# Decoder forward pass with MLA, S5, cross-attention and gated FFN blocks

A Trainium2 kernel in Tile, and a series of changes to it. Each change is traced through the code, then its result is given.

The kernel keeps the activations of 512 prompt and 64 sample tokens in SBUF as `X`, and a projection takes both operands split into a high and a low F32R part and issues three matmul passes into `psum` tiles of two banks each. `s5_params` returns a list `pieces` that computes the S5 tables and stores them in the DRAM tiles `F`, `WIN`, `T`, `WOUT` and `TAB`. `s5_mixer` is a software pipeline: iteration `i` projects block `i + 1`, forms state inputs for block `i`, scans block `i - 1`, forms outputs for block `i - 2` and applies the GELU to block `i - 3`. TensorE runs the matmuls, ScalarE, VectorE and GpSimd do the elementwise work, and the sync queue issues the DMAs. The order between engines comes from tracked reads and writes of each tile, and a pool slot is reused only after all accesses to its former tile.

## The inputs

The reference program's inputs, by name, type and shape:

~~~text
x_prompt: float32 [1, 512, 1024]
x_sample: float32 [1, 64, 1024]
cache_mla_latent: float32 [1, 1, 256, 256]
cache_mla_krope: float32 [1, 1, 256, 32]
state_conv: float32 [1, 1, 2, 512]
state_ssm_re: float32 [1, 1, 64, 64]
state_ssm_im: float32 [1, 1, 64, 64]
cache_mem_k: float32 [2, 1, 256, 4, 256]
cache_mem_v: float32 [2, 1, 256, 4, 256]
mem_prompt: float32 [1, 256, 1024]
ln_ffn1: float32 [2, 1024]
w_ffn1_gu: float32 [2, 1024, 5632]
w_ffn1_down: float32 [2, 2816, 1024]
ln_mix: float32 [2, 1024]
w_in_even: float32 [1, 1024, 2080]
q_norm: float32 [1, 256]
kv_norm: float32 [1, 256]
w_uq: float32 [1, 256, 768]
w_ukv: float32 [1, 256, 1024]
conv_w: float32 [1, 3, 512]
w_out_even: float32 [1, 1024, 1024]
w_in_odd: float32 [1, 1024, 1024]
ssm_a_re: float32 [1, 64, 64]
ssm_a_im: float32 [1, 64, 64]
ssm_b_re: float32 [1, 64, 64, 16]
ssm_b_im: float32 [1, 64, 64, 16]
ssm_c_re: float32 [1, 64, 16, 64]
ssm_c_im: float32 [1, 64, 16, 64]
ssm_log_dt: float32 [1, 64]
ssm_d: float32 [1, 1024]
w_glu: float32 [1, 1024, 2048]
ln_cross: float32 [2, 1024]
ln_mem: float32 [2, 1024]
w_xq: float32 [2, 1024, 1024]
w_xk: float32 [2, 1024, 1024]
w_xv: float32 [2, 1024, 1024]
w_xo: float32 [2, 1024, 1024]
ln_ffn2: float32 [2, 1024]
w_ffn2_gu: float32 [2, 1024, 5632]
w_ffn2_down: float32 [2, 2816, 1024]
ln_final: float32 [1024]
~~~

## The kernel

This version passes the check below. Parts that the changes do not touch are left out, as marked.

~~~python
import math
from contextlib import ExitStack
import numpy as np
import concourse.bass as bass
import concourse.tile as tile
from concourse import mybir
from concourse.masks import make_identity
F32 = mybir.dt.float32
F32R = mybir.dt.float32r
I32 = mybir.dt.int32
AF = mybir.ActivationFunctionType
ALU = mybir.AluOpType
AX = mybir.AxisListType
D = 1024
KT = 8
NP_ = 512
NS = 64
NT = 576
HF = 288
FF = 2816
NJ = 22
PARTS = ((0, 8), (8, 8), (16, 6))
PAST = 256
MEM = 256
EPS = 1e-6
JC = 74
SG = 64
SCALE_MLA = 96.0 ** -0.5
SCALE_X = 1.0 / 16.0
VEC = {}
# ... lines 31 to 35 left out
NVEC = _off
WG = 1024
class Kernel:
    def __init__(self, ctx, tc, a, o, upto=None, dbg=None):
        self.ctx, self.tc, self.nc, self.a, self.o = ctx, tc, tc.nc, a, o
        self.only, self.dbg = upto, dbg
        self.steps = []
        self.later = []
        self.bg = []
    def pool(self, name, bufs=1, **kw):
        return self.ctx.enter_context(self.tc.tile_pool(name=name, bufs=bufs, **kw))
    def ps(self, name="ps"):
        return self.psum.tile([128, 2, 512], F32, tag="ps", name=name)
    def tmp(self, tag, n=NT):
        return self.tmps.tile([128, 592], F32, tag=tag, name=tag)[:, :n]
    def phase_pool(self, st, name, bufs=1):
        st.setdefault("pools", []).append(self.tc.tile_pool(name=name, bufs=bufs))
        return st["pools"][-1].__enter__()
    @staticmethod
    def phase_end(st):
        for p in reversed(st.pop("pools")):
            p.__exit__(None, None, None)
    def operand(self, st):
        st["hh"] = self.hhl.tile([128, KT, NT], F32R, tag="hh", name="hh")
        st["hl"] = self.hhl.tile([128, KT, NT], F32R, tag="hl", name="hl")
    def vec(self, name, i, rows=slice(0, 128)):
        off, _ = VEC[name]
        return self.vecs[rows, off + i:off + i + 1]
    @staticmethod
    def h2(ap):
        return ap.rearrange("p (h n) -> p h n", h=2)
    def mm3(self, out, wh, wl, xh, xl, start, stop):
        mm = self.nc.tensor.matmul
        mm(out, wh, xh, start=start, stop=False)
        mm(out, wh, xl, start=False, stop=False)
        mm(out, wl, xh, start=False, stop=stop)
    def hi(self, out, in_, scale=None):
        if scale is None:
            self.nc.scalar.activation(out, in_, AF.Copy)
        else:
            self.nc.scalar.activation(out, in_, AF.Copy, scale=scale)
    def lo(self, out, in_, hi, scale=None):
        if scale is None:
            self.nc.vector.tensor_tensor(out, in_, hi.bitcast(F32), op=ALU.subtract)
        else:
            self.nc.vector.scalar_tensor_tensor(out, in_, scale, hi.bitcast(F32), op0=ALU.mult, op1=ALU.subtract)
    def step(self, fn, *granules):
        self.steps.append((fn, granules))
    def run_steps(self):
# ... lines 85 to 88 left out
        LD, LP = 3, 2
        def issue(i):
            ap = gran[i]() if callable(gran[i]) else gran[i]
            p, n = ap.shape
            t = self.wraw.tile([128, WG], F32, tag="wraw", name="wraw")
            nc.sync.dma_start(t[:p, :n], ap)
            raw[i] = (t, p, n)
        def prep(i):
            t, p, n = raw.pop(i)
            h = self.wgt.tile([128, WG], F32R, tag="wh", name="wh")
            l = self.wgt.tile([128, WG], F32R, tag="wl", name="wl")
            self.hi(h[:p, :n], t[:p, :n])
            self.lo(l[:p, :n], t[:p, :n], h[:p, :n])
            hl[i] = (h, l)
# ... lines 103 to 119 left out
        self.steps = []
    def defer(self, fn, n=2):
        self.later.append([n, fn])
    def tick(self):
        for e in self.later:
            e[0] -= 1
        ready = [e for e in self.later if e[0] < 0]
        self.later = [e for e in self.later if e[0] >= 0]
        for _, fn in ready:
            fn()
    def proj(self, ps, w, xh, xl, kt, M=128, n=HF, first=True, last=True, k0=0):
        wh, wl = w
        mm = self.nc.tensor.matmul
        passes = ((wh, xh), (wh, xl), (wl, xh))
        for k in range(kt):
            for pi, (ww, xx) in enumerate(passes):
                for h in range(2):
                    mm(ps[:M, h, :n], ww[:, k * M:(k + 1) * M], xx[:, k0 + k, h * n:(h + 1) * n],
                       start=first and k == 0 and pi == 0, stop=last and k == kt - 1 and pi == 2)
    def finalize(self, f, gain):
        nc = self.nc
        if f == 0:
            self.xh = self.xhl.tile([128, KT, NT], F32R, tag="xh", name="xh")
            self.xl = self.xhl.tile([128, KT, NT], F32R, tag="xl", name="xl")
            self.acc = self.one.tile([128, NT], F32, tag="acc", name="acc")
# ... lines 145 to 149 left out
        else:
            sq = self.small.tile([128, NT], F32, tag="sq", name="sq")
# ... lines 152 to 164 left out
    def stats_bcast(self, acc, inv_n, tag="R"):
        nc = self.nc
        ps = self.ps("ps_st")
        for h in range(2):
            nc.tensor.matmul(ps[:, h, :HF], inv_n, acc[:, h * HF:(h + 1) * HF], start=True, stop=True)
        v = self.tmp("ta")
        nc.vector.tensor_scalar(self.h2(v), ps[:, :, :HF], EPS, None, op0=ALU.add)
        R = self.one.tile([128, NT], F32, tag=tag, name=tag)
        self.rsqrt(v, R, lambda nm: self.tmp({"na": "tb", "nb": "tc"}[nm]))
        return R
    def stats_tok(self, acc, inv_n, mul):
# ... lines 176 to 180 left out
        v = self.small.tile([128, 5], F32, tag="tkv", name="tkv")
# ... lines 182 to 184 left out
        out = self.small.tile([128, 5], F32, tag="tko", name="tko")
        self.rsqrt(v, out, lambda nm: self.small.tile([128, 5], F32, tag="tk" + nm, name="tk" + nm))
# ... lines 187 to 214 left out
            def gate(w, j, first):
                ps = st["pg"] = self.ps("ps_g")
                self.proj(ps, w, self.xh, self.xl, KT)
                if first:
                    st["R"] = self.stats_bcast(self.acc, self.ones)
                t = self.tmp("ta")
                nc.vector.tensor_tensor(self.h2(t), ps[:, :, :HF], self.h2(st["R"]), op=ALU.mult)
                s = st["s"] = self.tmp("tb")
                nc.scalar.activation(s, t, AF.Silu)
# ... lines 224 to 234 left out
            def down(w, f, nj, last):
                ps = self.ps("ps_d")
                self.proj(ps, w, st["hh"], st["hl"], nj)
                x = self.X[:, f]
                nc.vector.scalar_tensor_tensor(self.h2(x), ps[:, :, :HF], 0.5, self.h2(x), op0=ALU.mult, op1=ALU.add)
                if last and gain_next is None:
                    self.final_tile(f)
                elif last:
                    self.finalize(f, gain_next)
# ... lines 244 to 250 left out
    def out_proj(self, w, gain_next, names=("hh", "hl"), st=None):
        nc = self.nc
        def one(wt, f):
            ps = self.ps("ps_o")
            self.proj(ps, wt, st["hh"], st["hl"], KT)
            x = self.X[:, f]
            nc.vector.tensor_tensor(self.h2(x), ps[:, :, :HF], self.h2(x), op=ALU.add)
            self.finalize(f, gain_next)
        for f in range(KT):
            self.step(lambda wt, f=f: one(wt, f), w[f])
    def even_mixer(self, gain_next):
        nc, a, o = self.nc, self.a, self.o
        V, S_, P_ = nc.vector, nc.scalar, nc.gpsimd
        st = {}
        NK = NT + PAST
        def begin(w):
            pl = st["pool"] = self.phase_pool(st, "mla")
            st["stage"] = self.phase_pool(st, "mlas", 5)
            t = lambda n, shape, dt=F32R: st.__setitem__(n, pl.tile(shape, dt, name=n))
# ... lines 270 to 285 left out
        def cq(w, i):
# ... lines 287 to 296 left out
            if i == 1:
                st["rq"] = self.stats_tok(st["accq"], self.ones_l, SCALE_MLA)
                st["nrq"] = self.small.tile([128, 5], F32, tag="nrq", name="nrq")
                V.tensor_scalar(st["nrq"], st["rq"], -1.0, None, op0=ALU.mult)
        def ckv(w, i):
            ps = self.ps("ps_k")
            self.proj(ps, w, self.xh, self.xl, KT)
            t = st[f"ckv{i}"] = self.tmp("td")
            V.tensor_tensor(self.h2(t), ps[:, :, :HF], self.h2(st["R"]), op=ALU.mult)
            self.sumsq(st, "acck", t, i)
        def kr(w):
            ps = self.ps("ps_r")
            self.proj(ps, w, self.xh, self.xl, KT)
            R = self.stats_bcast(st["acck"], self.ones_l, tag="R2")
# ... lines 311 to 335 left out
        def lat_out():
            for i in range(5):
# ... lines 338 to 342 left out
                so = st["stage"].tile([128, 288], F32, tag="so", name="so")
                S_.activation(so[:m], ps[:m, 0, :288], AF.Copy)
                dl, dk = (o["lat_p"][i * 128:(i + 1) * 128], o["kr_p"][i * 128:(i + 1) * 128]) if i < 4 else (o["lat_s"], o["kr_s"])
                def store(so=so, m=m, dl=dl, dk=dk):
                    nc.sync.dma_start(dl, so[:m, :256])
                    nc.sync.dma_start(dk, so[:m, 256:])
                self.defer(store)
        def gate_c(w, c):
            ps = self.ps("ps_gc")
            self.proj(ps, w, self.xh, self.xl, KT)
            t = st["gc"] = self.tmp("ta")
            V.tensor_tensor(self.h2(t), ps[:, :, :HF], self.h2(st["R"]), op=ALU.mult)
# ... lines 355 to 383 left out
        def conv_out():
            A = self.xhl.tile([128, KT * NT], F32R, tag="xh", name="mla_a")
            B = self.xhl.tile([128, KT * NT], F32R, tag="xl", name="mla_b")
# ... lines 387 to 395 left out
            so = st["stage"].tile([128, 288], F32, tag="so", name="so")
            V.tensor_copy(so[:16, :128], ps[:16, 0, :128])
            def store():
                for c in range(4):
                    nc.sync.dma_start(o["conv_p"][:, c * 128:(c + 1) * 128], so[4 * c:4 * c + 2, :128])
                    nc.sync.dma_start(o["conv_s"][:, c * 128:(c + 1) * 128], so[4 * c + 2:4 * c + 4, :128])
# ... lines 402 to 448 left out
        QT = ((3, 0, 0, 0, 0, 512, 128), (2, 0, 1, 0, 0, 384, 128), (0, 0, 1, 384, 0, 128, 128),
              (1, 1, 0, 0, 0, 256, 128), (4, 1, 1, 0, 512, 320, 64))
        PC = {3: ("pa", 0), 2: ("pa", 512), 0: ("pa", 896), 1: ("pb", 0), 4: ("pb", 256)}
        def scores(h):
# ... lines 453 to 455 left out
            mx = self.small.tile([128, 5], F32, tag="mx", name="mx")
            sm = self.small.tile([128, 5], F32, tag="sm", name="sm")
# ... lines 458 to 477 left out
        KC = {0: (0, 0, 0), 1: (0, 1, 0), 3: (0, 1, 384), 2: (1, 0, 0), 4: (1, 1, 0)}
        PT = {0: ("1", 0), 1: ("1", 512), 3: ("1", 896), 2: ("2", 0)}
# ... lines 480 to 548 left out
    def cross(self, l, gain_next):
        nc, a, o = self.nc, self.a, self.o
        V, S_, P_ = nc.vector, nc.scalar, nc.gpsimd
        mm = nc.tensor.matmul
        st = {}
        def begin():
            pl = self.phase_pool(st, f"x{l}")
            st["two"] = self.phase_pool(st, f"x{l}d", 2)
            t = lambda n, shape, dt=F32R: st.__setitem__(n, pl.tile(shape, dt, name=n))
# ... lines 558 to 565 left out
            acc = self.one.tile([128, NT], F32, tag="accl", name="accl")[:, :MEM]
# ... lines 567 to 582 left out
        def mem_stats():
# ... lines 584 to 591 left out
            R = st["mR"] = self.one.tile([128, NT], F32, tag="R2", name="R2")[:, :MEM + 2]
            self.rsqrt(v, R, lambda nm: self.tmp({"na": "tb", "nb": "tc"}[nm], MEM + 2))
        def q_proj(w, h, i):
            ps = self.ps("ps_q")
            self.proj(ps, w, self.xh, self.xl, KT)
            if h == 0 and i == 0:
                st["rs"] = self.stats_tok(self.acc, self.ones, SCALE_X)
                st["nrs"] = self.small.tile([128, 5], F32, tag="nrq", name="nrq")
                V.tensor_scalar(st["nrs"], st["rs"], -1.0, None, op0=ALU.mult)
            qh, ql = self.h2(st["qh"][:, i]), self.h2(st["ql"][:, i])
            self.hi(qh, ps[:, :, :HF])
            self.lo(ql, ps[:, :, :HF], qh)
        def mem_k(w, h, i):
            if h == 0 and i == 0:
                mem_stats()
            if i == 0:
                for n in ("kh", "kl", "vh", "vl"):
                    st[n, h] = st["two"].tile([128, 2, MEM], F32R, tag=n, name=n)
# ... lines 610 to 624 left out
            so = st["two"].tile([128, 2, MEM], F32, tag="so", name="so")
# ... lines 626 to 628 left out
        def mem_v(w, h, i):
# ... lines 630 to 643 left out
            so = st["two"].tile([128, 2, MEM], F32, tag="so", name="so")
# ... lines 645 to 650 left out
        def scores(w, h):
# ... lines 652 to 654 left out
            mx = self.small.tile([128, 5], F32, tag="mx", name="mx")
            sm = self.small.tile([128, 5], F32, tag="sm", name="sm")
# ... lines 657 to 677 left out
        def trans(h):
            psa, psb = self.ps("ps_ta"), self.ps("ps_tb")
            for k in range(2):
                for t in range(4):
                    nc.tensor.transpose(psa[:, k, t * 128:(t + 1) * 128], st["p"][:, t, k * 128:(k + 1) * 128], self.ident)
                nc.tensor.transpose(psb[:, 0, k * 64:(k + 1) * 64], st["p"][:NS, 4, k * 128:(k + 1) * 128], self.ident[:NS, :NS])
            for dst, src in ((slice(0, 512), psa), (slice(512, NT), psb[:, 0, :128].rearrange("p (k n) -> p k n", k=2))):
                self.hi(st["pth"][:, :, dst], src)
                self.lo(st["ptl"][:, :, dst], src, st["pth"][:, :, dst])
        def pv(w, h):
            ch, cl = (x[:, :512].rearrange("p (k n) -> p k n", k=2) for x in w)
            ph, pl = st["pth"], st["ptl"]
            for f in range(2):
                ps = self.ps("ps_pv")
                fs = slice(f * 128, (f + 1) * 128)
                for out, ts, vh, vl in ((ps[:, 0], slice(0, 512), st["vh", h], st["vl", h]), (ps[:, 1, :NS], slice(512, NT), ch, cl)):
                    for k in range(2):
                        for pi, (x, y) in enumerate(((vh, ph), (vl, ph), (vh, pl))):
                            mm(out, x[:, k, fs], y[:, k, ts], start=k == 0 and pi == 0, stop=k == 1 and pi == 2)
                for dst, src in ((slice(0, 512), ps[:, 0]), (slice(512, NT), ps[:, 1, :NS])):
                    self.hi(st["hh"][:, 2 * h + f, dst], src)
                    self.lo(st["hl"][:, 2 * h + f, dst], src, st["hh"][:, 2 * h + f, dst])
        def qkv(h):
            for i in range(2):
                self.step(lambda w, i=i: q_proj(w, h, i), a["xq"][l, 2 * h + i])
            for i in range(2):
                self.step(lambda w, i=i: mem_k(w, h, i), a["xk"][l, 2 * h + i])
            for i in range(2):
                self.step(lambda w, i=i: mem_v(w, h, i), a["xv"][l, h, i])
# ... lines 707 to 718 left out
        self.out_proj(a["xo"][l], gain_next, st=st)
        self.step(lambda: self.phase_end(st))
    def s5_params(self):
        nc, a = self.nc, self.a
        V, S_, P_ = nc.vector, nc.scalar, nc.gpsimd
        dr = self.dram
        d = self.s5d = {
            "F": dr.tile([2, 8, 4096], F32, name="s5f"),
            "TAB": dr.tile([8, 128, 3 * 592], F32, name="s5tab"),
            "WIN": dr.tile([8, 128, 2048], F32, name="s5win"),
            "T": dr.tile([8, 128, 2048], F32, name="s5t"),
            "WOUT": dr.tile([8, 128, 2048], F32, name="s5wout"),
        }
        st = {}
        pieces = []
        G = SG
        def cmul(e, o_r, o_i, ar, ai, br, bi, t):
            e.tensor_tensor(o_r, ar, br, op=ALU.mult)
            e.tensor_tensor(t, ai, bi, op=ALU.mult)
            e.tensor_tensor(o_r, o_r, t, op=ALU.subtract)
            e.tensor_tensor(o_i, ar, bi, op=ALU.mult)
            e.tensor_tensor(t, ai, br, op=ALU.mult)
            e.tensor_tensor(o_i, o_i, t, op=ALU.add)
        def start():
            pl = st["pl"] = self.phase_pool(st, "s5p")
            st["sr"] = pl.tile([128, 23, G], F32, name="sr")
            c1 = self.phase_pool(st, "s5c")
            cr = c1.tile([G, 129], F32, name="cr")
            nc.sync.dma_start(cr, a["ssm_cr"])
            m = {}
            for n in ("dt", "hp"):
                m[n] = c1.tile([G, 1], F32, name="s_" + n)
            for n in ("xr", "y", "k", "ya", "e1", "r8", "c1", "s1", "t", "n", "zr", "zi", "lr", "li", "uc", "us"):
                m[n] = c1.tile([G, G], F32, name="s_" + n)
            Fr = c1.tile([G, 8, G], F32, name="Fr")
            Fi = c1.tile([G, 8, G], F32, name="Fi")
            Pr = c1.tile([G, 9, G], F32, name="Pr")
            Pi = c1.tile([G, 9, G], F32, name="Pi")
            T4 = c1.tile([G, 4, G], F32, name="T4")
            TI = st["TI"] = c1.tile([G, 23, 2, G], F32, name="TI")
# ... lines 759 to 828 left out
            P_.tensor_copy(TI[:, 21, 1], m["us"])
        def f_store():
            for c, f in enumerate(st["F"]):
                nc.sync.dma_start(d["F"][c].rearrange("k (g p) -> g k p", p=G), f)
        def to_rows():
            for i0, n in ((0, 16), (16, 7)):
                ps = self.ps("ps_tr")
                pf = ps.rearrange("p b (t g) -> p (b t) g", g=G)
                for i in range(n):
                    nc.tensor.transpose(pf[:, i], st["TI"][:, i0 + i].rearrange("g h p -> g (h p)"), self.ident[:G, :G])
                S_.activation(st["sr"][:, i0:i0 + n], pf[:, :n], AF.Copy)
            st["pools"].pop().__exit__(None, None, None)
        def win_load(hf):
            if hf == 0:
                st["wp"] = self.phase_pool(st, "s5w")
            f = st["f"] = [st["wp"].tile([128, 32, G], F32, tag=f"f{c}", name="f") for c in range(2)]
            for c in range(2):
                for s in range(8):
                    nc.sync.dma_start(f[c][16 * s:16 * s + 16].rearrange("p g n -> p (g n)"),
                                      d["F"][c, s:s + 1, hf * 2048:(hf + 1) * 2048].broadcast_to((16, 2048)))
        def win_calc(i):
            pl = st["wp"]
            b = pl.tile([128, 2, 8, G], F32, tag="b", name="b")
            nc.sync.dma_start(b, a["ssm_bw"][i].rearrange("p (c g n) -> p c g n", c=2, g=8))
            fr, fi = (f[:, (i % 4) * 8:(i % 4) * 8 + 8] for f in st["f"])
            w = st["w"] = pl.tile([128, 8, 2, G], F32, tag="w", name="w")
            t = pl.tile([128, 8, G], F32, tag="t", name="t")
            cmul(P_, w[:, :, 0], w[:, :, 1], b[:, 0], b[:, 1], fr, fi, t)
        def split_store(i, src, name):
            hl = st["wp"].tile([128, 2, 1024], F32R, tag="hl", name="hl")
            self.hi(hl[:, 0].rearrange("p (g n) -> p g n", g=8), src)
            self.lo(hl[:, 1].rearrange("p (g n) -> p g n", g=8), src, hl[:, 0].rearrange("p (g n) -> p g n", g=8))
            st["store"] = lambda: nc.sync.dma_start(d[name][i], hl.rearrange("p h n -> p (h n)").bitcast(F32))
        def win_split(i):
            split_store(i, st["w"].rearrange("p g c n -> p g (c n)"), "WIN")
        def ca_begin():
            pl = st["wp"] = self.phase_pool(st, "s5o")
            st["x"] = [pl.tile([128, G, 16], F32, name=f"x{c}") for c in range(2)]
            st["bx"] = [pl.tile([128, G, 16], F32, name=f"bx{c}") for c in range(2)]
# ... lines 868 to 870 left out
            st["dd"] = pl.tile([16, G], F32, name="dd")
            nc.sync.dma_start(st["dd"], a["ssm_dd"])
            st["gp"] = [pl.tile([16, 2, 8, 240], F32R, name=f"gp{i}") for i in range(1)]
            for g in st["gp"]:
                P_.memset(g.bitcast(F32), 0.0)
        def bst():
            b0, b1 = st["bx"]
            z = lambda k: st["sr"][:, k].unsqueeze(2).broadcast_to((128, G, 16))
            P_.tensor_tensor(b0, b0, z(18), op=ALU.mult)
            P_.tensor_tensor(b1, b1, z(19), op=ALU.mult)
            P_.tensor_tensor(b0, b0, b1, op=ALU.add)
        def ca_calc(i):
            pl = st["wp"]
            ca = st["ca"] = pl.tile([128, 8, 9, 16], F32, tag="ca", name="ca")
            t = pl.tile([128, 8, 9, 16], F32, tag="cat", name="cat")
            gs = slice(8 * i, 8 * i + 8)
            sh = (128, 8, 9, 16)
            x = [v[:, gs].unsqueeze(2).broadcast_to(sh) for v in st["x"]]
            p = [st["sr"][:, 9 * c:9 * c + 9, gs].rearrange("p k g -> p g k").unsqueeze(3).broadcast_to(sh) for c in range(2)]
            P_.tensor_tensor(ca, x[0], p[0], op=ALU.mult)
            P_.tensor_tensor(t, x[1], p[1], op=ALU.mult)
            P_.tensor_tensor(ca, ca, t, op=ALU.add)
        def ca_split(i):
            split_store(i, st["ca"][:, :, 1:].rearrange("p g k c -> p g (k c)"), "WOUT")
        def local(i):
            ps = self.ps("ps_g")
            pf = ps[:16].rearrange("p b (g n) -> p (b g) n", g=4)
            for g in range(8):
                nc.tensor.matmul(pf[:, g], st["bx"][0][:, 8 * i + g], st["ca"][:, g, 0:8].rearrange("p k c -> p (k c)"),
                                 start=True, stop=True)
            gf = st["wp"].tile([16, 8, 128], F32, tag="gf", name="gf")
            S_.activation(gf, pf, AF.Copy)
            dg = st["wp"].tile([16, 8, 16], F32, tag="dg", name="dg")
            V.tensor_tensor(dg, self.ident[:16, :16].unsqueeze(1).broadcast_to((16, 8, 16)),
                            st["dd"][:, 8 * i:8 * i + 8].unsqueeze(2).broadcast_to((16, 8, 16)), op=ALU.mult)
            V.tensor_tensor(gf[:, :, :16], gf[:, :, :16], dg, op=ALU.add)
            gp = st["gp"][0]
            self.hi(gp[:, 0, :, 112:], gf)
            self.lo(gp[:, 1, :, 112:], gf, gp[:, 0, :, 112:])
            def t_store():
                for s in range(8):
                    nc.sync.dma_start(d["T"][i, 16 * s:16 * s + 16].rearrange("p (h n) -> p h n", n=128),
                                      gp.rearrange("p h g n -> p (h g) n")[:, :, 112 - 16 * s:240 - 16 * s].bitcast(F32))
            st["t_store"] = t_store
        def rot_begin(hf):
            if hf == 0:
                st["wp"] = self.phase_pool(st, "s5r")
            pl = st["wp"]
            tb = st["tb"] = pl.tile([128, 4, 3, 8, JC], F32, tag="tb", name="tb")
            gs = slice(32 * hf, 32 * hf + 32)
            v = lambda k: st["sr"][:, k, gs].rearrange("p (f g) -> p f g", f=4)
            P_.memset(tb[:, :, 0:2, :, 73], 0.0)
            P_.memset(tb[:, :, 0, :, 64], 1.0)
            P_.memset(tb[:, :, 1, :, 64], 0.0)
            P_.tensor_copy(tb[:, :, 0, :, 0], v(20))
            P_.tensor_copy(tb[:, :, 1, :, 0], v(21))
            for f in range(4):
                P_.tensor_copy(tb[:, f, 2], v(22)[:, f].unsqueeze(2).broadcast_to((128, 8, JC)))
            P_.memset(tb[:, :, 2, :, 0], 0.0)
            P_.memset(tb[:, :, 2, :, 64], 0.0)
        def rot_step(m, f):
            tb = st["tb"][:, f]
            t = st["wp"].tile([128, 8, 32], F32, tag="rt", name="rt")
            e = lambda c: tb[:, c, :, m - 1:m].broadcast_to((128, 8, m))
            cmul(P_, tb[:, 0, :, m:2 * m], tb[:, 1, :, m:2 * m], tb[:, 0, :, 0:m], tb[:, 1, :, 0:m], e(0), e(1), t[:, :, :m])
        def rot_end(hf):
            tb = st["tb"]
            P_.tensor_copy(tb[:, :, 0, :, 65:73], tb[:, :, 0, :, 0:8])
            P_.tensor_copy(tb[:, :, 1, :, 65:73], tb[:, :, 1, :, 0:8])
        def rot_store(hf):
            for f in range(4):
                nc.sync.dma_start(d["TAB"][4 * hf + f], st["tb"][:, f].rearrange("p c g n -> p (c g n)"))
        skip = lambda: None
        pieces += [start, skip, skip, skip, skip, f_store, to_rows]
        for hf in range(2):
            pieces.append(lambda hf=hf: win_load(hf))
            for i in range(4 * hf, 4 * hf + 4):
                pieces += [lambda i=i: win_calc(i), skip, lambda i=i: win_split(i), skip, skip, lambda: st["store"]()]
        close = lambda: st["pools"].pop().__exit__(None, None, None)
        pieces += [skip, close, ca_begin, bst]
        for i in range(8):
            pieces += [lambda i=i: ca_calc(i), skip, skip, lambda i=i: ca_split(i), lambda i=i: local(i), skip, skip,
                       lambda: st["store"](), lambda: st["t_store"]()]
        pieces += [close]
        for hf in range(2):
            pieces.append(lambda hf=hf: rot_begin(hf))
            for m in (1, 2, 4, 8, 16, 32):
                if m < 8:
                    pieces.append(lambda m=m: [rot_step(m, f) for f in range(4)])
                else:
                    for f in range(4):
                        pieces.append(lambda m=m, f=f: rot_step(m, f))
            pieces += [lambda hf=hf: rot_end(hf)] + [skip] * 5 + [lambda hf=hf: rot_store(hf)]
        return pieces + [lambda: self.phase_end(st)]
    def s5_mixer(self, gain_next):
        nc, a, o = self.nc, self.a, self.o
        V, S_, P_ = nc.vector, nc.scalar, nc.gpsimd
        mm = nc.tensor.matmul
        d = self.s5d
        st = {}
        GN = 8 * JC
        flat = lambda t: t.rearrange("p g j -> p (g j)")
        g8 = lambda t: t.rearrange("p (g j) -> p g j", j=JC)
        def begin():
            pl = self.phase_pool(st, "s5")
            st["two"] = self.phase_pool(st, "s5d", 2)
            t = lambda n, shape, dt=F32R: st.__setitem__(n, pl.tile(shape, dt, name=n))
            t("win", [128, 2, 8, 128])
            t("tt", [128, 2, 8, 128])
            t("wout", [128, 2, 8, 128])
            t("tab", [128, 3, GN], F32)
            t("h0", [128, SG], F32)
            t("fs", [128, 2, SG], F32)
            st["dd"] = [(self.dram.tile([128, 8, JC], F32, name=f"s5u{i}"), self.dram.tile([128, 8, JC], F32, name=f"s5y{i}"))
                        for i in range(2)]
            nc.sync.dma_start(st["h0"], a["ssm_h0"])
            self.operand(st)
        def load(n, f, half=None):
            src = d[{"win": "WIN", "tt": "T", "wout": "WOUT"}[n]][f].rearrange("p (h g n) -> p h g n", h=2, g=8)
            gs = slice(0, 8) if half is None else slice(4 * half, 4 * half + 4)
            for h in range(2) if half is not None else (slice(0, 2),):
                nc.sync.dma_start(st[n][:, h, gs].bitcast(F32), src[:, h, gs])
        def load_tab(f):
            nc.sync.dma_start(st["tab"].rearrange("p c n -> p (c n)"), d["TAB"][f])
        def u_evict(f, ps):
            if f == 0:
                st["R"] = self.stats_bcast(self.acc, self.ones)
            u = st["u", f] = st["two"].tile([128, 8, JC], F32, tag="u", name="u")
            P_.memset(u[:, :, 64:65], 0.0)
            P_.memset(u[:, :, 73:74], 0.0)
            for b, c0, j0, nj in ((0, 0, 0, 36), (1, 0, 36, 28), (1, 224, 65, 8)):
                n = 8 * nj
                r0 = b * HF + c0
                V.tensor_tensor(u[:, :, j0:j0 + nj].rearrange("p s j -> p j s"),
                                ps[:, b, c0:c0 + n].rearrange("p (j s) -> p j s", s=8),
                                st["R"][:, r0:r0 + n].rearrange("p (j s) -> p j s", s=8), op=ALU.mult)
        def u_write(f):
            u, du = st.pop(("u", f)), st["dd"][f % 2][0]
            for g in range(8):
                nc.sync.dma_start(du.rearrange("(s c) g j -> g c s j", c=16)[g], u[16 * g:16 * g + 16])
        def u_read(f):
            r = self.tmps.tile([128, 592], F32, tag="td", name="td")
            nc.sync.dma_start(r, flat(st["dd"][f % 2][0]))
            uh = st["uh", f] = st["two"].tile([128, 8, JC], F32R, tag="uh", name="uh")
            ul = st["ul", f] = st["two"].tile([128, 8, JC], F32R, tag="ul", name="ul")
            self.hi(flat(uh), r)
            self.lo(flat(ul), r, flat(uh))
        def states(f):
            ps = st.pop(("s", f))
            ps4 = ps[:, :, :4 * JC]
            tab = st["tab"]
            h2 = self.h2
            cos, sgn, dec = (tab[:, c] for c in range(3))
            t1 = self.tmps.tile([128, 592], F32, tag="ta", name="ta")
            t2 = self.tmps.tile([128, 592], F32, tag="tb", name="tb")
            gg = self.tmps.tile([128, 592], F32, tag="tc", name="tc")
            lo, hi = slice(0, 64), slice(64, 128)
            V.tensor_tensor(h2(t2[lo]), ps4[hi], h2(sgn[hi]), op=ALU.mult)
            V.tensor_tensor(h2(t2[hi]), ps4[lo], h2(sgn[lo]), op=ALU.mult)
            V.tensor_tensor(h2(t1), ps4, h2(cos), op=ALU.mult)
            P_.tensor_tensor(t1, t1, t2, op=ALU.add)
            P_.tensor_copy(g8(t1)[:, :, 64], st["h0"][:, 8 * f:8 * f + 8])
            V.tensor_tensor_scan(gg, dec, t1, 0.0, op0=ALU.mult, op1=ALU.add)
            V.tensor_tensor(t2[lo], gg[hi], sgn[hi], op=ALU.mult)
            V.tensor_tensor(t2[hi], gg[lo], sgn[lo], op=ALU.mult)
            V.tensor_tensor(t1, gg, cos, op=ALU.mult)
            H = g8(gg)
            P_.tensor_tensor(H[:, :, 1:74], g8(t1)[:, :, 0:73], g8(t2)[:, :, 0:73], op=ALU.subtract)
            P_.memset(H[:, :, 0:1], 0.0)
            hh = st["sh", f] = st["two"].tile([128, 8, JC], F32R, tag="sh", name="sh")
            hl = st["sl", f] = st["two"].tile([128, 8, JC], F32R, tag="sl", name="sl")
            self.hi(hh, H)
            self.lo(hl, H, hh)
            P_.tensor_copy(st["fs"][:, 0, 8 * f:8 * f + 8], H[:, :, 64])
            P_.tensor_copy(st["fs"][:, 1, 8 * f:8 * f + 8], H[:, :, 73])
        def p3(out, w, g, xh, xl, start, stop):
            self.mm3(out, w[:, 0, g], w[:, 1, g], xh[:, g], xl[:, g], start, stop)
        def y_evict(f, ps):
            y = self.tmps.tile([128, 592], F32, tag="td", name="td")
            S_.activation(self.h2(y), ps[:, :, :4 * JC], AF.Copy)
            nc.sync.dma_start(flat(st["dd"][f % 2][1]), y)
        def y_read(f):
            dy = st["dd"][f % 2][1]
            y = st["y", f] = self.tmps.tile([128, 592], F32, tag="tb", name="tb")
            for g in range(8):
                nc.sync.dma_start(g8(y)[16 * g:16 * g + 16], dy.rearrange("(s c) g j -> g c s j", c=16)[g])
        def gelu(f):
            y8 = g8(st.pop(("y", f)))
            ge = self.tmp("ta")
            for t0, j0, nj in ((0, 0, 64), (512, 65, 8)):
                S_.activation(ge[:, t0:t0 + 8 * nj].rearrange("p (j s) -> p s j", s=8), y8[:, :, j0:j0 + nj], AF.Gelu_apprx_tanh)
            self.hi(st["hh"][:, f], ge)
            self.lo(st["hl"][:, f], ge, st["hh"][:, f])
        def iterate(w, i):
            fp, fc, fy = i + 1, i, i - 2
            ok = lambda f: 0 <= f < 8
            if ok(i):
                load("win", i)
                u_write(i)
            if ok(i - 3):
                y_read(i - 3)
            if ok(i - 1):
                states(i - 1)
            if ok(i):
                u_read(i)
            if ok(i - 3):
                gelu(i - 3)
            psp = self.ps("ps_u") if fp < 8 else None
            psy = self.ps("ps_y") if 0 <= fy < 8 else None
            pss = None
            def p_k(k):
                if psp is None:
                    return
                for pi, (ww, xx) in enumerate(((w[0], self.xh), (w[0], self.xl), (w[1], self.xh))):
                    for h in range(2):
                        mm(psp[:, h, :HF], ww[:, k * 128:(k + 1) * 128], xx[:, k, h * HF:(h + 1) * HF],
                           start=k == 0 and pi == 0, stop=k == 7 and pi == 2)
            def y_g(g):
                if psy is None:
                    return
                out = psy[:, g // 4, (g % 4) * JC:(g % 4 + 1) * JC]
                p3(out, st["tt"], g, st["uh", fy], st["ul", fy], True, False)
                p3(out, st["wout"], g, st["sh", fy], st["sl", fy], False, True)
            def c_g(g):
                if not 0 <= fc < 8:
                    return
                out = pss[:, g // 4, (g % 4) * JC:(g % 4 + 1) * JC]
                p3(out, st["win"], g, st["uh", fc], st["ul", fc], True, True)
            for g in range(8):
                y_g(g)
                if g < 6:
                    p_k(g)
                if g % 4 == 3 and ok(fy + 1):
                    load("tt", fy + 1, g // 4)
                    load("wout", fy + 1, g // 4)
            if psy is not None:
                y_evict(fy, psy)
            if ok(i):
                load_tab(i)
            if 0 <= fc < 8:
                pss = st["s", fc] = self.ps("ps_s")
            for g in range(8):
                if g % 4 == 0:
                    p_k(6 + g // 4)
                c_g(g)
            if psp is not None:
                u_evict(fp, psp)
        def glu(w, f, gate):
            ps = self.ps("ps_o")
            self.proj(ps, w, st["hh"], st["hl"], KT)
            if gate:
                s = st["s"] = self.tmp("tc")
                S_.activation(self.h2(s), ps[:, :, :HF], AF.Sigmoid)
                return
            t = self.tmp("td")
            x = self.X[:, f]
            V.tensor_tensor(self.h2(t), ps[:, :, :HF], self.h2(st["s"]), op=ALU.mult)
            V.tensor_tensor(x, x, t, op=ALU.add)
            self.finalize(f, gain_next)
        def states_out():
            for i, g in enumerate("ps"):
                ps = self.ps("ps_t")
                nc.tensor.transpose(ps[:SG, 0, :128], st["fs"][:, i], self.ident)
                so = st["two"].tile([128, 128], F32, tag="so", name="so")
                S_.activation(so[:SG], ps[:SG, 0, :128], AF.Copy)
                def store(so=so, g=g):
                    nc.sync.dma_start(o[f"sre_{g}"], so[:SG, 0:64])
                    nc.sync.dma_start(o[f"sim_{g}"], so[:SG, 64:128])
                self.defer(store)
        self.step(begin)
        for i in range(-1, 11):
# ... lines 1142 to 1146 left out
        for f in range(KT):
            self.step(lambda w, f=f: glu(w, f, True), a["glu"][8 + f])
            self.step(lambda w, f=f: glu(w, f, False), a["glu"][f])
        self.step(lambda: self.phase_end(st))
    def final_tile(self, f):
        nc = self.nc
        if f == 0:
            self.fin = {}
            pl = self.phase_pool(self.fin, "fin")
            self.fin["y"] = pl.tile([128, 5, D], F32, name="fy")
            self.acc = self.one.tile([128, NT], F32, tag="acc", name="acc")
            nc.scalar.activation(self.acc, self.X[:, f], AF.Square)
        else:
            sq = self.small.tile([128, NT], F32, tag="sq", name="sq")
# ... lines 1161 to 1172 left out
    def final(self):
# ... lines 1174 to 1176 left out
        for i in range(5):
# ... lines 1178 to 1182 left out
            nc.sync.dma_start(o["y_prompt"][i * 128:(i + 1) * 128] if i < 4 else o["y_sample"], y[:m, i])
        self.phase_end(self.fin)
    def proj1(self, out, w, xh, xl):
        wh, wl = w
        for k in range(KT):
            for pi, (ww, xx) in enumerate(((wh, xh), (wh, xl), (wl, xh))):
                self.nc.tensor.matmul(out, ww[:, k * 128:(k + 1) * 128], xx[:, k], start=k == 0 and pi == 0,
                                      stop=k == KT - 1 and pi == 2)
    def sumsq(self, st, name, t, i):
        nc = self.nc
        if i == 0:
            st[name] = self.one.tile([128, NT], F32, tag="accl", name="accl")
            nc.scalar.activation(st[name], t, AF.Square)
        else:
            sq = self.small.tile([128, NT], F32, tag="sq", name="sq")
            nc.scalar.activation(sq, t, AF.Square)
            nc.gpsimd.tensor_tensor(st[name], st[name], sq, op=ALU.add)
    def build(self):
# ... lines 1201 to 1208 left out
        self.small = self.pool("small", bufs=2)
        self.tmps = self.pool("tmps", bufs=2)
        self.dram = self.pool("dram", space=bass.MemoryType.DRAM)
        self.psum = self.pool("psum", bufs=4, space=bass.MemoryType.PSUM)
        self.vecs = self.const.tile([128, NVEC], F32, name="vecs")
        nc.sync.dma_start(self.vecs, a["vecs"])
        self.X = self.res.tile([128, KT, NT], F32, name="X")
# ... lines 1216 to 1218 left out
        self.ident = self.const.tile([128, 128], F32, name="ident")
        make_identity(nc, self.ident)
        self.ones = self.const.tile([128, 128], F32, name="ones")
        nc.vector.memset(self.ones, 1.0 / D)
        self.ones_l = self.const.tile([128, 128], F32, name="ones_l")
        nc.vector.memset(self.ones_l, 1.0 / 256)
        first = "ln_ffn1" if self.only is None else {"ffn1": "ln_ffn1", "mix_": "ln_mix", "cros": "ln_cross", "ffn2": "ln_ffn2"}[self.only[0][:4]]
        l0 = 0 if self.only is None else int(self.only[0][-1])
        for f in range(KT):
            self.finalize(f, lambda f: (first, 8 * l0 + f))
        self.phases()
        self.run_steps()
        if self.dbg is not None:
            nc.sync.dma_start(self.dbg, self.X.rearrange("p k n -> p (k n)"))
def host_arrays(i):
    f = lambda n: np.asarray(i[n], dtype=np.float32)
    out = {}
    def cols(w):
        K, M = w.shape
        return np.ascontiguousarray(w.reshape(K // 128, 128, M // 128, 128).transpose(2, 1, 0, 3).reshape(M // 128, 128, K))
    def gu(w):
        L = w.shape[0]
        t = w.reshape(L, KT, 128, 2, NJ, 128).transpose(0, 4, 3, 2, 1, 5)
        return np.ascontiguousarray(t.reshape(L, 2 * NJ, 128, WG))
    x = np.concatenate([f("x_prompt")[0], f("x_sample")[0]], 0)
    out["xt"] = np.ascontiguousarray(x.T.reshape(KT, 128, NT).transpose(1, 0, 2).reshape(128, KT * NT))
    def pv(v):
        return v.reshape(-1, 128).T
    parts = [pv(f(n)) for n in ("ln_ffn1", "ln_mix", "ln_cross", "ln_ffn2", "ln_mem", "ln_final", "q_norm", "kv_norm")]
    parts.append(pv(f("conv_w")[0]))
    parts.append(pv(f("ssm_d")[0]))
    parts.append(pv(f("state_conv")[0, 0]))
    out["vecs"] = np.ascontiguousarray(np.concatenate(parts, 1))
    for n in ("1", "2"):
# ... lines 1253 to 1280 left out
    for c in range(4):
        for b in (1056, 1568, 544):
            blocks.append(we[:, b + c * 128:b + (c + 1) * 128])
    out["win"] = cols(np.concatenate(blocks, 1))
    out["wout"] = cols(f("w_out_even")[0])
    uq = f("w_uq")[0].reshape(256, 8, 96)
    ukv = f("w_ukv")[0].reshape(256, 8, 128)
    kmaj = lambda w: w.reshape(2, 128, -1).transpose(1, 0, 2).reshape(128, -1)
    gr = []
    for h in range(8):
        q = uq[:, h]
        gr.append(kmaj(np.concatenate([q, swap(q[:, 64:])], 1)))
        if h % 2 == 0:
            gr.append(kmaj(np.concatenate([ukv[:, h, :64], ukv[:, h + 1, :64]], 1)))
        if h % 4 == 1:
            gr.append(kmaj(np.concatenate([ukv[:, h - 1 + e, 64:] for e in range(4)], 1)))
    out["wqkv"] = np.ascontiguousarray(np.concatenate(gr, 1))
    out["past_lat"] = np.ascontiguousarray(f("cache_mla_latent")[0, 0].T.reshape(2, 128, PAST).transpose(1, 0, 2).reshape(128, 2 * PAST))
# ... lines 1299 to 1303 left out
    out["rope"] = np.concatenate([np.ones((64, NT), np.float32), c, c, -s, s], 0).astype(np.float32)
    return out
OUTS = [("y_prompt", (512, D)), ("y_sample", (64, D)), ("lat_p", (512, 256)), ("kr_p", (512, 32)), ("conv_p", (2, 512)),
        ("sre_p", (64, 64)), ("sim_p", (64, 64)), ("mem_k_p", (2, 256, D)), ("mem_v_p", (2, 256, D)),
        ("lat_s", (64, 256)), ("kr_s", (64, 32)), ("conv_s", (2, 512)), ("sre_s", (64, 64)), ("sim_s", (64, 64))]
SCRATCH = 1024
def make(nc, arrays, upto=None, dbg=None):
    a = {n: nc.dram_tensor(f"in_{n}", v.shape, mybir.dt.from_np(v.dtype), kind="ExternalInput").ap() for n, v in arrays.items()}
    o = {n: nc.dram_tensor(f"out_{n}", s, F32, kind="ExternalOutput").ap() for n, s in OUTS}
    d = nc.dram_tensor("dbg", dbg, F32, kind="ExternalOutput").ap() if dbg else None
    with tile.TileContext(nc) as tc, ExitStack() as ctx:
        ctx.enter_context(tc.manual_schedule())
        Kernel(ctx, tc, a, o, upto, d).build()
def kernel(**inputs):
# ... lines 1318 to 1323 left out
    g = lambda n, *shape: r[f"out_{n}"].reshape(shape)
    return (g("y_prompt", 1, 512, D), g("y_sample", 1, 64, D), g("lat_p", 1, 1, 512, 256), g("kr_p", 1, 1, 512, 32),
            g("conv_p", 1, 1, 2, 512), g("sre_p", 1, 1, 64, 64), g("sim_p", 1, 1, 64, 64),
            g("mem_k_p", 2, 1, MEM, 4, 256), g("mem_v_p", 2, 1, MEM, 4, 256),
# ... lines 1328 to 1330 left out
~~~

## The check

Each version is built for the chip and then run in the instruction-level simulator with its race detector on. The run must end, and the outputs must be finite and agree with the reference within bounds. A version can fail by a data race (a PSUM bank conflict among them), a semaphore race, a deadlock, NaN or inf, wrong values, a read of memory that it has not written, or a refusal by the build. The simulator fills memory that was never written with NaN and refuses most reads of bytes that still belong to an earlier tile. Tile gives a tile its slot at its first write; tiles of one tag take their slots in the order in which the code first writes them, while other ready work may be reordered; a deadlock over slots is found when the kernel is built.

## Change 1, to the kernel above

~~~diff
--- before.py
+++ after.py
@@ -985,13 +985,9 @@
                         for i in range(2)]
             nc.sync.dma_start(st["h0"], a["ssm_h0"])
             self.operand(st)
-        def load(n, f, half=None):
-            src = d[{"win": "WIN", "tt": "T", "wout": "WOUT"}[n]][f].rearrange("p (h g n) -> p h g n", h=2, g=8)
-            gs = slice(0, 8) if half is None else slice(4 * half, 4 * half + 4)
-            for h in range(2) if half is not None else (slice(0, 2),):
-                nc.sync.dma_start(st[n][:, h, gs].bitcast(F32), src[:, h, gs])
-        def load_tab(f):
-            nc.sync.dma_start(st["tab"].rearrange("p c n -> p (c n)"), d["TAB"][f])
+        def load(n, f):
+            src = {"win": "WIN", "tt": "T", "wout": "WOUT"}[n]
+            nc.sync.dma_start(st[n].rearrange("p h g n -> p (h g n)").bitcast(F32), d[src][f])
         def u_evict(f, ps):
             if f == 0:
                 st["R"] = self.stats_bcast(self.acc, self.ones)
@@ -1019,6 +1015,7 @@
             ps = st.pop(("s", f))
             ps4 = ps[:, :, :4 * JC]
             tab = st["tab"]
+            nc.sync.dma_start(tab.rearrange("p c n -> p (c n)"), d["TAB"][f])
             h2 = self.h2
             cos, sgn, dec = (tab[:, c] for c in range(3))
             t1 = self.tmps.tile([128, 592], F32, tag="ta", name="ta")
@@ -1051,11 +1048,10 @@
             nc.sync.dma_start(flat(st["dd"][f % 2][1]), y)
         def y_read(f):
             dy = st["dd"][f % 2][1]
-            y = st["y", f] = self.tmps.tile([128, 592], F32, tag="tb", name="tb")
+            y = self.tmps.tile([128, 592], F32, tag="tb", name="tb")
+            y8 = g8(y)
             for g in range(8):
-                nc.sync.dma_start(g8(y)[16 * g:16 * g + 16], dy.rearrange("(s c) g j -> g c s j", c=16)[g])
-        def gelu(f):
-            y8 = g8(st.pop(("y", f)))
+                nc.sync.dma_start(y8[16 * g:16 * g + 16], dy.rearrange("(s c) g j -> g c s j", c=16)[g])
             ge = self.tmp("ta")
             for t0, j0, nj in ((0, 0, 64), (512, 65, 8)):
                 S_.activation(ge[:, t0:t0 + 8 * nj].rearrange("p (j s) -> p s j", s=8), y8[:, :, j0:j0 + nj], AF.Gelu_apprx_tanh)
@@ -1063,18 +1059,18 @@
             self.lo(st["hl"][:, f], ge, st["hh"][:, f])
         def iterate(w, i):
             fp, fc, fy = i + 1, i, i - 2
-            ok = lambda f: 0 <= f < 8
-            if ok(i):
+            if 0 <= i < 8:
                 load("win", i)
                 u_write(i)
-            if ok(i - 3):
-                y_read(i - 3)
-            if ok(i - 1):
+            if 0 <= fy - 1 < 8:
+                y_read(fy - 1)
+            if 0 <= i - 1 < 8:
                 states(i - 1)
-            if ok(i):
+            if 0 <= i < 8:
                 u_read(i)
-            if ok(i - 3):
-                gelu(i - 3)
+            if 0 <= fy < 8:
+                load("tt", fy)
+                load("wout", fy)
             psp = self.ps("ps_u") if fp < 8 else None
             psy = self.ps("ps_y") if 0 <= fy < 8 else None
             pss = None
@@ -1100,13 +1096,8 @@
                 y_g(g)
                 if g < 6:
                     p_k(g)
-                if g % 4 == 3 and ok(fy + 1):
-                    load("tt", fy + 1, g // 4)
-                    load("wout", fy + 1, g // 4)
             if psy is not None:
                 y_evict(fy, psy)
-            if ok(i):
-                load_tab(i)
             if 0 <= fc < 8:
                 pss = st["s", fc] = self.ps("ps_s")
             for g in range(8):
~~~

The change loads `tt` and `wout` whole at the top of `iterate`, loads `tab` inside `states`, and folds `gelu` into `y_read`. Two things are to be checked: whether `tt`, `wout` and `tab` each hold the block their readers expect at every iteration, and whether the `ta` and `tb` tiles of `y_read` and `states` get their slots in an order that lets every earlier tile be released.

In iteration `i` the top of `iterate` calls `load("tt", fy)` and `load("wout", fy)` with `fy = i - 2`, and the `y_g` loop below reads both tiles for that same `fy`. One DMA fills all 2,048 elements of each partition. The earlier readers are the `y_g` matmuls of iteration `i - 1`, which stand earlier in the code, so the overwrite waits for them. `states(f)` issues its copy of `d["TAB"][f]` before any read through `cos`, `sgn` or `dec`, and those reads wait for it. All three tiles hold the block that is read.

`tmps` has two slots per tag, and an iteration that runs both functions writes two `ta` and two `tb` tiles: `y` and `ge` in `y_read`, then `t1` and `t2` in `states`. `y` is last read by the `Gelu_apprx_tanh` activations and `ge` by `self.lo`, both inside `y_read`. `t1` and `t2` are last read by the subtract into `H`. Each tile's last use precedes the first write of the next tile of its tag, so no release depends on a later tile.

Verdict: it passes the check.

Result: the version passed the check.

## Change 2, to the kernel above

~~~diff
--- before.py
+++ after.py
@@ -1019,6 +1019,7 @@
             ps = st.pop(("s", f))
             ps4 = ps[:, :, :4 * JC]
             tab = st["tab"]
+            nc.sync.dma_start(tab.rearrange("p c n -> p (c n)"), d["TAB"][f])
             h2 = self.h2
             cos, sgn, dec = (tab[:, c] for c in range(3))
             t1 = self.tmps.tile([128, 592], F32, tag="ta", name="ta")
~~~

The change adds to `states` a DMA from `d["TAB"][f]` into `tab`, beside the existing `load_tab(i)` in `iterate`. Two things are to be checked: whether the added DMA is ordered after the `load_tab` write and before the reads through `cos`, `sgn` and `dec`, and whether `tab` holds the block of the `f` that `states` is processing when those reads run.

`load_tab(i)` stands in `iterate` after `y_evict`, and `states(i - 1)` stands near the top. The last `load_tab` ahead of `states(f)` is therefore `load_tab(f)`, issued in iteration `f`, and the added DMA follows in iteration `f + 1`. The Trainium skill, page "DMA: Bandwidth & Descriptors", says that two DMAs on one queue are not ordered in their writes, so the queue alone gives nothing. Both name the same tile `st["tab"]`, all 3 x 592 elements per partition, so the tracked write-after-write makes the second wait for the first one's completion. The multiplies and the scan read that tile and wait for the added DMA.

Both DMAs read `d["TAB"][f]`, so the second writes the same block again. Block `f + 1` comes with `load_tab(i)`, which is issued after `states(i - 1)` and waits for its last read of `tab`, the multiply of `gg` by `cos`. In iteration 8 there is no `load_tab`, and `states(7)` reads block 7. Each of the eight calls reads its own block.

Verdict: it passes the check.

Result: the version passed the check.

## Change 3, on top of change 1

~~~diff
--- before.py
+++ after.py
@@ -945,14 +945,14 @@
         for hf in range(2):
             pieces.append(lambda hf=hf: win_load(hf))
             for i in range(4 * hf, 4 * hf + 4):
-                pieces += [lambda i=i: win_calc(i), skip, lambda i=i: win_split(i), skip, skip, lambda: st["store"]()]
+                pieces += [lambda i=i: win_calc(i), skip, lambda i=i: win_split(i)]
         close = lambda: st["pools"].pop().__exit__(None, None, None)
-        pieces += [skip, close, ca_begin, bst]
+        pieces += [skip] * 6 + [close, ca_begin, bst]
         for i in range(8):
-            pieces += [lambda i=i: ca_calc(i), skip, skip, lambda i=i: ca_split(i), lambda i=i: local(i), skip, skip,
-                       lambda: st["store"](), lambda: st["t_store"]()]
-        pieces += [close]
+            pieces += [lambda i=i: ca_calc(i), skip, skip, lambda i=i: ca_split(i), lambda i=i: local(i)]
+        pieces += [skip] * 6 + [close]
         for hf in range(2):
+            pieces += [skip] * 6
             pieces.append(lambda hf=hf: rot_begin(hf))
             for m in (1, 2, 4, 8, 16, 32):
                 if m < 8:
@@ -960,8 +960,8 @@
                 else:
                     for f in range(4):
                         pieces.append(lambda m=m, f=f: rot_step(m, f))
-            pieces += [lambda hf=hf: rot_end(hf)] + [skip] * 5 + [lambda hf=hf: rot_store(hf)]
-        return pieces + [lambda: self.phase_end(st)]
+            pieces.append(lambda hf=hf: rot_end(hf))
+        return pieces + [skip] * 12 + [lambda: self.phase_end(st)]
     def s5_mixer(self, gain_next):
         nc, a, o = self.nc, self.a, self.o
         V, S_, P_ = nc.vector, nc.scalar, nc.gpsimd
~~~

The change takes the `st["store"]`, `st["t_store"]` and `rot_store` entries out of `pieces` and adds runs of `skip` around the pool closings and rotations. Two things are to be checked: whether each pool closed by `close` or `phase_end` stays open until the last use of its tiles, and whether `WIN`, `WOUT`, `T` and `TAB` are written before `s5_mixer` reads them.

`close` leaves the innermost pool. `s5w` is last used by `win_split(7)`, and six `skip` entries stand before its `close`. `s5o` is last used by `local(7)`, again with six before `close`. `s5r` and `s5p` end at `phase_end`, twelve `skip` entries after `rot_end(1)`. Every pool outlives the pieces that use its tiles.

`split_store` writes `hl` in SBUF but issues no store: it assigns `st["store"]` a lambda whose body is the DMA into `d[name][i]`. That DMA exists only once the lambda is called, and the diff deletes each `lambda: st["store"]()` entry from both loops. Eight calls of `win_split` therefore leave `WIN` without a write.

In `s5_mixer`, iteration 0 of `iterate` begins with `load("win", i)`, which copies `d["WIN"][0]`. All 128 by 2,048 elements were never written, so they are NaN. `T`, `WOUT` and `TAB` lose their stores in the same way, but `TAB` is first read in iteration 1 by `states(0)` and the other two in iteration 2, so `WIN` is met first.

Verdict: it produces NaN or inf.

Result: the version produced NaN or inf.

~~~text
NonfiniteError: s5win_148 has 262144 nan elements, 100%
~~~

## Change 4, on top of change 1

~~~diff
--- before.py
+++ after.py
@@ -937,22 +937,21 @@
             tb = st["tb"]
             P_.tensor_copy(tb[:, :, 0, :, 65:73], tb[:, :, 0, :, 0:8])
             P_.tensor_copy(tb[:, :, 1, :, 65:73], tb[:, :, 1, :, 0:8])
-        def rot_store(hf):
             for f in range(4):
-                nc.sync.dma_start(d["TAB"][4 * hf + f], st["tb"][:, f].rearrange("p c g n -> p (c g n)"))
+                self.defer(lambda f=f: nc.sync.dma_start(d["TAB"][4 * hf + f], tb[:, f].rearrange("p c g n -> p (c g n)")), 4)
         skip = lambda: None
-        pieces += [start, skip, skip, skip, skip, f_store, to_rows]
+        pieces += [start, skip, skip, skip, skip, to_rows]
         for hf in range(2):
             pieces.append(lambda hf=hf: win_load(hf))
             for i in range(4 * hf, 4 * hf + 4):
-                pieces += [lambda i=i: win_calc(i), skip, lambda i=i: win_split(i), skip, skip, lambda: st["store"]()]
+                pieces += [lambda i=i: win_calc(i), skip, lambda i=i: win_split(i)]
         close = lambda: st["pools"].pop().__exit__(None, None, None)
-        pieces += [skip, close, ca_begin, bst]
+        pieces += [skip] * 6 + [close, ca_begin, bst]
         for i in range(8):
-            pieces += [lambda i=i: ca_calc(i), skip, skip, lambda i=i: ca_split(i), lambda i=i: local(i), skip, skip,
-                       lambda: st["store"](), lambda: st["t_store"]()]
-        pieces += [close]
+            pieces += [lambda i=i: ca_calc(i), skip, skip, lambda i=i: ca_split(i), lambda i=i: local(i)]
+        pieces += [skip] * 6 + [close]
         for hf in range(2):
+            pieces += [skip] * 6
             pieces.append(lambda hf=hf: rot_begin(hf))
             for m in (1, 2, 4, 8, 16, 32):
                 if m < 8:
@@ -960,8 +959,8 @@
                 else:
                     for f in range(4):
                         pieces.append(lambda m=m, f=f: rot_step(m, f))
-            pieces += [lambda hf=hf: rot_end(hf)] + [skip] * 5 + [lambda hf=hf: rot_store(hf)]
-        return pieces + [lambda: self.phase_end(st)]
+            pieces.append(lambda hf=hf: rot_end(hf))
+        return pieces + [skip] * 12 + [lambda: self.phase_end(st)]
     def s5_mixer(self, gain_next):
         nc, a, o = self.nc, self.a, self.o
         V, S_, P_ = nc.vector, nc.scalar, nc.gpsimd
~~~

The change replaces `rot_store` with deferred stores in `rot_end`, takes `f_store`, `st["store"]` and `st["t_store"]` out of `pieces`, and adds runs of `skip`. Two things are to be checked: whether `F`, `WIN`, `WOUT` and `T` are written before `win_load` and `load` read them, and whether the deferred `TAB` stores are issued before `tb` is reallocated or its pool closes.

`f_store` holds the DMA that copies `st["F"]` into `d["F"]`. The diff drops it from the first line of `pieces`, which now runs `start`, four `skip` entries and `to_rows`, and then `win_load(0)`. The first DMA there reads `d["F"][c, s:s + 1, hf * 2048:(hf + 1) * 2048]` with all three indices 0, broadcast to 16 partitions. Nothing has filled that row, so every element it copies is NaN, and the other fifteen copies of that call read unwritten rows too. The failure is met at this read of `F`.

`WIN`, `WOUT` and `T` lose their stores as well, since the `st["store"]` and `st["t_store"]` entries are gone. Their readers are the `load` calls in `s5_mixer`, which uses the tables that these pieces prepare, so `F` comes first.

`rot_end` defers four `TAB` stores with count 4, and `tick` calls each on its fifth pass. Six `skip` entries precede `rot_begin(1)` and twelve precede `phase_end`. All of this stands behind both `win_load` entries in `pieces`, so the NaN read of `F` precedes any `TAB` store.

Verdict: it produces NaN or inf.

Result: the version produced NaN or inf.

~~~text
NonfiniteError: s5f_146 has 32768 nan elements, 100%
~~~
